# A change to a kernel

A Trainium2 kernel in raw Bass. Each change is traced through the code before it is run; then its result is given, and at the end why.

## The inputs

From the reference program:

~~~python
D_MODEL = 1024
BATCH = 1
SEQ = 128
DEPTH = 2
DEC_BATCH = 1
DEC_SEQ = 512
PAST_LEN = 128
GRID_W = 64
POS_BASE = 10000.0
N_EVEN = (DEPTH + 1) // 2
N_ODD = DEPTH // 2
N_DIR = 2
A_HEADS = 12
A_HEAD_DIM = 64
D_A = A_HEADS * A_HEAD_DIM
DECAY_LORA = 64
AAA_LORA = 64
GATE_LORA = 128
B_GROUPS = 4
B_GROUP_DIM = 64
D_B = B_GROUPS * B_GROUP_DIM
D_C = 512
CONV_WIDTH = 31
D_HEADS = 4
D_HEAD_DIM = 128
D_D = D_HEADS * D_HEAD_DIM
CHUNK = 128
N_EXPERTS = 16
D_EXPERT = 1024
EC_FACTOR = 2
RMS_EPS = 1e-6
LN_EPS = 1e-5
GN_EPS = 64e-5
kernel_name = 'hybrid_rwkv7_fnet_conformer_gmlp_ec_moe_diffusion_step'
~~~

The reference program's inputs, by name, type and shape:

~~~text
x_prompt: float32 [1, 128, 1024]
x_sample: float32 [1, 512, 1024]
state_wkv: float32 [1, 1, 2, 12, 64, 64]
c: float32 [1, 1024]
c_ctx: float32 [1024]
mod_w: float32 [2, 1024, 6144]
mod_b: float32 [2, 6144]
norm_mix: float32 [2, 1024]
norm_ffn: float32 [2, 1024]
final_norm: float32 [1024]
ev_w_in: float32 [1, 1024, 2560]
ev_w_out: float32 [1, 1024, 1024]
ev_mu_rkv: float32 [1, 3, 768]
ev_mu_wag: float32 [1, 3, 1024]
ev_w0: float32 [1, 2, 768]
ev_w1: float32 [1, 2, 1024, 64]
ev_w2: float32 [1, 2, 64, 768]
ev_a0: float32 [1, 2, 768]
ev_a1: float32 [1, 2, 1024, 64]
ev_a2: float32 [1, 2, 64, 768]
ev_g1: float32 [1, 1024, 128]
ev_g2: float32 [1, 128, 768]
ev_k_k: float32 [1, 768]
ev_k_a: float32 [1, 768]
ev_r_k: float32 [1, 12, 64]
ev_gn_w: float32 [1, 768]
ev_gn_b: float32 [1, 768]
od_w_in: float32 [1, 1024, 2048]
od_w_out: float32 [1, 1024, 1024]
od_conv_w: float32 [1, 31, 512]
od_conv_b: float32 [1, 512]
od_cln_g: float32 [1, 512]
od_cln_b: float32 [1, 512]
od_vln_g: float32 [1, 512]
od_vln_b: float32 [1, 512]
od_w_s: float32 [1, 4, 128, 128]
od_b_s: float32 [1, 4, 128]
moe_router: float32 [2, 1024, 16]
moe_router_b: float32 [2, 16]
moe_w_gate: float32 [2, 16, 1024, 1024]
moe_w_up: float32 [2, 16, 1024, 1024]
moe_w_down: float32 [2, 16, 1024, 1024]
~~~

## The kernel

This version passes the check below. Parts that the changes do not touch are left out, as marked.

~~~python
from contextlib import ExitStack, contextmanager
import numpy as np
import concourse.bass as bass
from concourse import mybir
ALU = mybir.AluOpType
ACT = mybir.ActivationFunctionType
AX = mybir.AxisListType
F32 = mybir.dt.float32
F32R = mybir.dt.float32r
U8 = mybir.dt.uint8
U32 = mybir.dt.uint32
P = 128
D = 1024
KC = D // P
NS, NP = 512, 128
T = NS + NP
NT = T // P
ST = NS // P
SEGS = ((0, 0, NS), (1, NS, T))
HP = 6
HD = 64
E = 16
CAPS, CAPP = 2 * NS // E, 2 * NP // E
# ... lines 24 to 26 left out
EXPH = float(np.exp(-0.5))
# ... lines 28 to 30 left out
for _name, _w in (("mod_b", 96), ("norm_mix", 16), ("norm_ffn", 16), ("final", 8), ("mu_wag", 24), ("cond", 16),
                  ("conv_w", 4 * TAPS), ("conv_b", 4), ("cln_g", 4), ("cln_b", 4), ("vln_g", 4), ("vln_b", 4)):
    VEC[_name] = (_n, _n + _w)
    _n += _w
# ... lines 35 to 41 stand in the diff
NKEEP = CST["rsel"][1]
HPV = dict(mu=0, w0=3, a0=5, k_k=7, k_a=8, r_k=9, gn_w=10, gn_b=11)
NHPV = 12
def bcast(ap, axis, n):
    ap = ap.unsqueeze(axis)
    shape = list(ap.shape)
    shape[axis] = n
    return ap.broadcast_to(shape)
def build(nc, t):
    ctx = ExitStack()
    with ctx:
        def sb(name, shape, dt=F32):
            return ctx.enter_context(nc.sbuf_tensor(name, shape, dt))
        lasting, passing = {}, {}
        scope = []
        def sem(name):
            if name.startswith(("slab", "act_done", "dve_done", "pool_done", "sp_done", "pe_done", "swdma")):
                if name not in lasting:
                    lasting[name] = ctx.enter_context(nc.semaphore(name))
                return lasting[name]
            if name not in passing:
                passing[name] = scope[-1].enter_context(nc.semaphore(name))
            return passing[name]
# ... lines 65 to 72 left out
        x = sb("x", [P, KC, T])
        h = sb("h", [P, KC, T])
        vec = sb("vec", [P, NVEC])
        cst = sb("cst", [P, NKEEP])
        mod = sb("mod", [P, 2, 6, KC, 2])
        gain = sb("gain", [P, 4, KC, 2])
        mean1024 = sb("mean1024", [P, P])
        mean512 = sb("mean512", [P, P])
# ... lines 81 to 86 stand in the diff
        def pair(q):
            return psf[:, q * 1024:q * 1024 + T]
        def token_sums(q):
            return ps[:, 2 * q + 1, 384:384 + NT]
        def square_x(act, m):
            act.wait_ge(sem("x_ready"), 1).then_inc(sem("x_ready"), -1)
            if m == 4:
                act.wait_ge(sem("xsq_used"), 1).then_inc(sem("xsq_used"), -1)
            act.activation(h[:, m % 4], x[:, m], ACT.Square).then_inc(sem("xsq_ready"), 1)
        def sum_x(pe, k, q=3):
            pe.wait_ge(sem("xsq_ready"), 4).then_inc(sem("xsq_ready"), -4)
            for a, b in ((0, NS), (NS, T)):
                for i in range(4):
                    last = pe.matmul(pair(q)[32 * i:32 * i + 32, a:b], mean1024[:, 0:32], h[:, i, a:b], start=k == 0, stop=k == 1, tile_position=(0, 32 * i))
            if k == 0:
# ... lines 102 to 107 stand in the diff
        def turn_sums(pe, q=3):
            pe.wait_ge(sem("xsums_copied"), 1).then_inc(sem("xsums_copied"), -1)
            for tt in range(NT):
                last = pe.matmul(token_sums(q)[:, tt:tt + 1], h[:, 4, tt * P:(tt + 1) * P], C("rsel")[:, 0:1], start=True, stop=True)
            return last
        def keep_busy(pe, bank, n):
            for _ in range(n):
                pe.matmul(ps[:, bank, 0:P], ident, ident, start=True, stop=True)
# ... lines 116 to 118 left out
        def C(name):
            lo, hi = CST[name]
            return cst[:, lo:hi] if hi <= NKEEP else work["tables"][:, lo - NKEEP:hi - NKEEP]
# ... lines 122 to 135 left out
        ident = C("ident")
        for name in [f"slab{n}" for n in range(8)] + ["slab_free"] + ["act_done", "dve_done", "pool_done", "sp_done", "pe_done"]:
            sem(name)
        act_done, dve_done, pool_done, sp_done = (sem(e + "_done") for e in ("act", "dve", "pool", "sp"))
        @contextmanager
        def mixer_memory(layer):
            with ExitStack() as mem:
                mix = mem.enter_context(nc.sbuf_tensor(f"mix_{layer}", [P, KC, T], F32))
                lora = mem.enter_context(nc.sbuf_tensor(f"lora_{layer}", [P, 3, T], F32))
                tables = mem.enter_context(nc.sbuf_tensor(f"tables_{layer}", [P, NCST - NKEEP], F32))
                m8 = mem.enter_context(nc.sbuf_tensor(f"m8_{layer}", [P, LEVELS, 2, 2 * HD], U8))
                size = 32416
                area = mem.enter_context(nc.sbuf_tensor(f"wk_{layer}", [P, size], F32))
                work.update(area=area, size=size, mix=mix, lora=lora, tables=tables, m8=m8)
                yield
                work.clear()
        RAW = 6
        @contextmanager
        def expert_memory(layer):
            with ExitStack() as mem:
                def tile(name, shape, dt=F32):
                    work[name] = mem.enter_context(nc.sbuf_tensor(f"{name}_{layer}", shape, dt))
                tile("raw", [P, RAW, 4, D])
# ... lines 159 to 164 stand in the diff
                work.update(area=work["raw"][:, RAW - 1:].rearrange("p a c n -> p (a c n)"), size=4 * D)
                yield
                work.clear()
        def root_rates(act, q=3):
            act.activation(tokstat[:, 0], token_sums(q), ACT.Sqrt, bias=eps[:, 0:1]).then_inc(sem("ms_root"), 1)
        def token_rates(dve):
            dve.wait_ge(sem("ms_root"), 1).then_inc(sem("ms_root"), -1)
            dve.reciprocal(tokstat[:, 1], tokstat[:, 0]).then_inc(sem("rate_ready"), 1)
        def spread_rates(pe):
            pe.wait_ge(sem("rate_ready"), 1).then_inc(sem("rate_ready"), -1)
            for tt in range(NT):
                last = pe.matmul(pair(0)[:, tt * P:(tt + 1) * P], bcast(tokstat[:, 1, tt], 1, P), ident, start=True, stop=True)
            last.then_inc(sem("spread"), 1)
        def scale_x(dve, l, n):
            dve.wait_ge(sem("spread"), 1).then_inc(sem("spread"), -1)
            def prompt(c):
                dve.wait_ge(sem("scaled_d"), 1).then_inc(sem("scaled_d"), -1)
                dve.tensor_scalar(h[:, c, NS:T], h[:, c, NS:T], gain[:, 2 * l + n, c, 1:2], mod[:, l, 3 * n, c, 1:2], ALU.mult, ALU.add).then_inc(sem("h_prompt"), 1)
            for c in range(KC):
                dve.tensor_tensor(h[:, c, 0:NS], x[:, c, 0:NS], pair(0)[:, 0:NS], ALU.mult).then_inc(sem("scaled"), 1)
                dve.tensor_tensor(h[:, c, NS:T], x[:, c, NS:T], pair(0)[:, NS:T], ALU.mult).then_inc(sem("scaled_d"), 1)
                if c:
                    prompt(c - 1)
            prompt(KC - 1)
        def shift_x(act, l, n):
            for c in range(KC):
                act.wait_ge(sem("scaled"), 1).then_inc(sem("scaled"), -1)
                act.activation(h[:, c, 0:NS], h[:, c, 0:NS], ACT.Identity, scale=gain[:, 2 * l + n, c, 0:1], bias=mod[:, l, 3 * n, c, 0:1]).then_inc(sem("h_sample"), 1)
        def norm(l, n, prefetch=None):
            with stage() as block:
                @block.scalar
                def _(act):
                    root_rates(act)
                    if n is not None:
                        shift_x(act, l, n)
                        act.wait_ge(sem("h_sample"), KC).then_inc(sem("h_sample"), -KC)
                @block.tensor
                def _(pe):
# ... lines 203 to 205 left out
                def _(dve):
                    token_rates(dve)
                    if n is not None:
                        scale_x(dve, l, n)
                        dve.wait_ge(sem("h_prompt"), KC).then_inc(sem("h_prompt"), -KC)
# ... lines 211 to 215 left out
                def _(sp):
# ... lines 217 to 228 left out
        def first_weights():
            cv = Carve(PAIR0[0])
# ... lines 231 to 243 left out
        def load_mods(sp, n):
            sp.wait_ge(sem("slab_free"), 1).then_inc(sem("slab_free"), -1)
            l, part, k = n // 12, n // 2 % 6, n % 2
            sp.dma_start(mod_ring()[:, n % RING], t["mod_w"][l, k * 512:(k + 1) * 512, part * D:(part + 1) * D].rearrange("(c p) n -> p c n", p=P)).then_inc(sem(f"slab{n % RING}"), 16)
        def mod_slab(pe, n):
# ... lines 249 to 258 left out
            if final:
                pe.drain().then_inc(sem("rows_ready"), 1)
        def mod_turn(pe, parts, bank=6):
# ... lines 262 to 266 left out
        def copy_rows(act):
            act.wait_ge(sem("rows_ready"), 1).then_inc(sem("rows_ready"), -1)
            act.activation(mod_rows(), psf[:, 6 * 512:8 * 512], ACT.Copy).then_inc(sem("rows_copied"), 1)
        def take_mods(dve, a, b, bank=6):
            dve.wait_ge(sem("mod_done"), 1).then_inc(sem("mod_done"), -1)
            out = mod[:, :, :, :, :].rearrange("p l s j r -> p (l s) j r")[:, a:b]
            bias = V("mod_b").rearrange("p (s j) -> p s j", j=KC)[:, a:b]
            got = ps[:, bank, 0:2 * KC * (b - a)].rearrange("p (j s r) -> p s j r", j=KC, r=2)
# ... lines 275 to 279 left out
        def take_gain(dve, l, n):
            part, g = ((1, "norm_mix"), (4, "norm_ffn"))[n]
# ... lines 282 to 284 left out
        def opening():
            mix, lora = work["mix"], work["lora"]
            cv = Carve()
# ... lines 288 to 291 left out
            cv = Carve(PAIR0[1])
# ... lines 293 to 301 left out
            dft64 = C("dft64")
            halves = ((0, NS), (NS, T))
            SUMS = 2
            with stage() as block:
                @block.sync
                def _(sp):
# ... lines 308 to 310 left out
                    sp.dma_start(work["tables"][:, :], t["cst"][:, NKEEP:]).then_inc(sem("const_in"), 16)
# ... lines 312 to 331 left out
                def _(pool):
# ... lines 333 to 354 left out
                def _(pe):
                    def channels(c):
                        pe.wait_ge(sem("h_sample"), 1).then_inc(sem("h_sample"), -1)
                        pe.wait_ge(sem("h_prompt"), 1).then_inc(sem("h_prompt"), -1)
# ... lines 359 to 419 left out
                def _(act):
                    def done(*names):
                        act.wait_ge(act_done, 1).then_inc(act_done, -1)
                        for name in names:
                            act.sem_inc(sem(name), 1)
# ... lines 425 to 453 left out
                def _(dve):
                    def done(n=1):
                        dve.wait_ge(dve_done, n).then_inc(dve_done, -n)
# ... lines 457 to 460 left out
                        dve.sem_inc(sem("h_prompt"), 1)
# ... lines 462 to 512 left out
        def even_heads():
            mix, lora, wk = work["mix"], work["lora"], work["area"]
# ... lines 515 to 522 left out
            wg = ca(P)
# ... lines 524 to 549 left out
            headones = C("headones")
            eye64 = C("eye64")
            tri = C("tri").rearrange("p (z n) -> p z n", z=2)
# ... lines 553 to 568 left out
            with stage() as block:
                @block.sync
                def _(sp):
# ... lines 572 to 617 left out
                def _(pe):
# ... lines 619 to 878 left out
                def _(act):
                    def done(*names):
                        act.wait_ge(act_done, 1).then_inc(act_done, -1)
                        for name in names:
                            act.sem_inc(sem(name), 1)
# ... lines 884 to 1028 left out
                def _(pool):
# ... lines 1030 to 1033 left out
                    with pool.Fori(0, HP) as i:
                        for s in (K, Q, VV):
                            src, out = raw[:, place[s]], shf[:, place[s]]
# ... lines 1037 to 1052 left out
                def _(dve):
                    def done(n=1):
                        dve.wait_ge(dve_done, n).then_inc(dve_done, -n)
# ... lines 1056 to 1079 left out
                    def shift(s):
                        src, out = raw[:, place[s]], shf[:, place[s]]
# ... lines 1082 to 1184 left out
                    def old_states():
                        dve.wait_ge(sem("state_in"), 16).then_inc(sem("state_in"), -16)
                        for hh in range(2):
                            lo, hi = hh * HD, hh * HD + HD
                            dve.tensor_scalar(s0[lo:hi, 0, 0, lo:hi], stin[lo:hi, 0], ec[lo:hi, 0, 0:1], None, ALU.mult).then_inc(dve_done, 1)
                            dve.tensor_scalar(s0[lo:hi, 1, ST - 1, lo:hi], stin[lo:hi, 1], ec[lo:hi, 1, ST - 1:ST], None, ALU.mult).then_inc(dve_done, 1)
                        dve.tensor_tensor(ecc[:, 0, 1:ST], ec[:, 0, 0:ST - 1], ec[:, 0, 1:ST], ALU.mult).then_inc(dve_done, 1)
                        dve.tensor_tensor(ecc[:, 1, 0:ST - 1], ec[:, 1, 0:ST - 1], ec[:, 1, 1:ST], ALU.mult).then_inc(dve_done, 1)
# ... lines 1193 to 1195 left out
                    def heads(i, following):
                        n = 0
                        for tt in range(NT):
                            for z in range(2):
                                for hh in range(2):
                                    dve.wait_ge(sem("mat_ready"), 1).then_inc(sem("mat_ready"), -1)
                                    dve.tensor_tensor(mat[:, tt, z, hh].rearrange("p k n -> p (k n)"), ps[:, 4 + (n + 2) % 4], tri[:, z], ALU.mult).then_inc(sem("mat_read"), 1)
# ... lines 1203 to 1221 left out
                        def advance(j):
# ... lines 1223 to 1225 left out
                            dve.tensor_tensor(stmp[:, 0:2], ps[:, 4, 0:2 * P].rearrange("p (u n) -> p u n", u=2), cells_of(s0f, j), ALU.add).then_inc(dve_done, 1)
                            done()
                            for z, nx in ((0, j + 1), (1, ST - 2 - j)):
                                dve.scalar_tensor_tensor(s0[:, z, nx], stmp[:, z], ecc[:, z, nx:nx + 1], headones, ALU.mult, ALU.mult).then_inc(dve_done, 1)
                            done(2)
                            dve.sem_inc(sem("s0_ready"), 1)
                            if j == 0:
                                for hh in range(2):
                                    lo, hi = hh * HD, hh * HD + HD
                                    for z in range(2):
                                        dve.tensor_scalar(sout[lo:hi, z], ps[lo:hi, 4, (2 + z) * P + lo:(2 + z) * P + hi], ec[lo:hi, z, ST:ST + 1], None, ALU.mult).then_inc(dve_done, 1)
# ... lines 1237 to 1280 left out
                    shift(Q)
# ... lines 1282 to 1284 left out
                    shift(VV)
# ... lines 1286 to 1291 left out
                        heads(i, True)
                    heads(HP - 1, False)
        def out_proj(l):
# ... lines 1295 to 1300 stand in the diff
                    for m in range(KC):
                        if m < 2:
                            last = out_chunk(pe, m, HP - 1, False, True)
                        else:
                            if m % 2 == 0:
                                pe.wait_ge(sem(f"slab{m // 2}"), 16).then_inc(sem(f"slab{m // 2}"), -16)
                            if m >= 4:
                                pe.wait_ge(sem("out_read"), 2 if m == 4 else 1).then_inc(sem("out_read"), -2 if m == 4 else -1)
# ... lines 1309 to 1320 stand in the diff
                        square_x(act, m)
# ... lines 1322 to 1329 stand in the diff
                        dve.wait_ge(dve_done, 2).then_inc(dve_done, -2)
                        dve.sem_inc(sem("out_read"), 1)
# ... lines 1332 to 1359 stand in the diff
                def _(pool):
                    pool.memset(zero, 0.0).then_inc(pool_done, 1)
                    pool.memset(idx[:, E:], 0).then_inc(pool_done, 1)
                    pool.memset(val[:, E:], 0.0).then_inc(pool_done, 1)
                    pool.memset(left, -1.0).then_inc(pool_done, 1)
                    pool.memset(vi, 0.0).then_inc(pool_done, 1)
# ... lines 1366 to 1407 stand in the diff
                        last = pe.matmul(ps[CAPS:CAP, 4, k * E:(k + 1) * E], vi[32:32 + E, k, 0:CAPP], ident[32:32 + E, 32:32 + E], start=True, stop=True, tile_position=(32, 64))
# ... lines 1409 to 1437 stand in the diff
                    dve.tensor_tensor(lg, lg, bcast(mx, 2, E), ALU.subtract).then_inc(sem("lg_ready"), 1)
                    dve.wait_ge(sem("exp_done"), 1).then_inc(sem("exp_done"), -1)
                    dve.tensor_reduce(mx, aff, AX.X, ALU.add).then_inc(dve_done, 1)
                    done()
                    dve.reciprocal(mx, mx).then_inc(dve_done, 1)
                    done()
                    dve.tensor_tensor(aff, aff, bcast(mx, 2, E), ALU.mult).then_inc(sem("aff_ready"), 1)
                    dve.wait_ge(sem("left_ready"), 1).then_inc(sem("left_ready"), -1)
                    dve.wait_ge(sem("affT_ready"), 1).then_inc(sem("affT_ready"), -1)
                    dve.tensor_copy(left[0:E], ps[0:E, 5]).then_inc(dve_done, 1)
                    dve.tensor_copy(left[32:32 + E, 0:NP], ps[32:32 + E, 6, 0:P]).then_inc(dve_done, 1)
                    done(2)
                    for n in range(CAPS // 8):
                        top = 48 if n < CAPP // 8 else E
# ... lines 1452 to 1459 left out
                    dve.tensor_copy(vi[0:E, 0], pick[0:E]).then_inc(dve_done, 1)
                    dve.tensor_scalar(vi[32:32 + E, 0, 0:CAPP], pick[32:32 + E, 0:CAPP], float(NS), None, ALU.add).then_inc(dve_done, 1)
# ... lines 1462 to 1464 left out
                    dve.tensor_copy(idx[:, 0:E], ps[0:CAP, 4, 0:E]).then_inc(dve_done, 1)
                    dve.tensor_scalar(val[:, 0:E], ps[0:CAP, 4, E:2 * E], 0.5, None, ALU.mult).then_inc(dve_done, 1)
                    done(2)
        def load_raw(sp, l, i, n):
            name, ee = (("moe_w_gate", 0), ("moe_w_up", 0), ("moe_w_gate", 1), ("moe_w_up", 1), ("moe_w_down", 0), ("moe_w_down", 1))[n // 2]
            w = t[name][l].rearrange("(q e) (k c p) n -> q e k p c n", e=2, k=2, p=P)
            src = w[i, ee, n % 2] if isinstance(i, int) else w[bass.ds(i, 1), ee, n % 2].rearrange("a p c n -> p (a c) n")
            sp.dma_start(work["raw"][:, n % RAW], src).then_inc(sem(f"slab{n % RAW}"), 16)
        def experts(l):
# ... lines 1474 to 1496 left out
            with stage() as block:
                @block.sync
                def _(sp):
# ... lines 1500 to 1517 left out
                def _(pool):
                    fetched = [l * (E // 2 + 1) * 16] * 2
                    added = l * E * 16
                    def fetch(ee, e):
                        pool.indirect_dma_start(xtok[:, ee], None, t["hrow"][:, :], bass.IndirectOffsetOnAxis(idx[:, e:e + 1], 0)).then_inc(sem(f"swdma_x{ee}"), 16)
# ... lines 1523 to 1552 left out
                def _(pe):
# ... lines 1554 to 1630 left out
                def _(act):
# ... lines 1632 to 1635 left out
                    def take_y(ee):
# ... lines 1637 to 1640 left out
                        for q in range(4):
                            act.activation(ys[CAPS:CAP, ee, 256 * q:256 * q + 256], ps[32 * q:32 * q + CAPP, bank_of(DOWN, ee) + 1, 0:256], ACT.Copy).then_inc(act_done, 1)
# ... lines 1643 to 1645 left out
                    def tanh_gate(ee):
                        act.wait_ge(sem("acc_ready"), 2).then_inc(sem("acc_ready"), -2)
                        act.activation(th, spread(bank_of(GATE, ee)), ACT.Tanh, scale=0.5).then_inc(sem("tanh_ready"), 1)
                    def copy_hid(ee):
                        act.wait_ge(sem("samples_turned"), 1).then_inc(sem("samples_turned"), -1)
                        act.activation(hid_slots(XS[ee])[0], turned_hid(4 * ee)[0], ACT.Copy).then_inc(sem("hT_ready"), 1)
# ... lines 1652 to 1672 left out
                def _(dve):
                    def two_experts(which):
                        dve.tensor_copy(half, vals[:, which]).then_inc(dve_done, 1)
                        dve.wait_ge(dve_done, 1).then_inc(dve_done, -1)
                        for ee in range(2):
                            dve.wait_ge(sem("tanh_ready"), 1).then_inc(sem("tanh_ready"), -1)
                            dve.scalar_tensor_tensor(th, th, 1.0, spread(bank_of(GATE, ee)), ALU.add, ALU.mult).then_inc(dve_done, 1)
# ... lines 1680 to 1699 left out
                    for m in range(KC):
                        dve.wait_ge(sem("sum_ready"), 1).then_inc(sem("sum_ready"), -1)
                        for r, a, b in SEGS:
                            dve.scalar_tensor_tensor(x[:, m, a:b], pair(m % 3)[:, a:b], mod[:, l, 5, m, r:r + 1], x[:, m, a:b], ALU.mult, ALU.add).then_inc(dve_done, 1)
# ... lines 1704 to 1711 left out
        def odd_mixer():
            PADW = 15
            W = T + 4 * PADW
            WO = W - 2 * PADW
# ... lines 1716 to 1719 left out
            cv = Carve()
            vn = cv(4, T)
            cv = Carve(4 * T + 4 * KC * 512)
# ... lines 1723 to 1731 left out
            cw = cv(4, TAPS)
            half = cv(2, 4)
# ... lines 1734 to 1736 left out
            turned = lambda q: (q + 1) % 3
            place = lambda q: pair(turned(q) if q < 3 else q)
            out_place = lambda m: (2, 0, 1, 3, 2, 0, 1, 2)[m]
            def seg(ap, off):
                return ap[:, 0:NS], ap[:, off:off + NP]
            both = ((0, NS), (NS, T))
            with stage() as block:
                @block.sync
                def _(sp):
# ... lines 1746 to 1751 stand in the diff
                @block.tensor
                def _(pe):
                    reader = []
# ... lines 1755 to 1761 left out
                    def tile(m, by, ready):
                        q = take(by)
                        for a, b in both:
                            for c in range(KC):
                                last = pe.matmul(place(q)[:, a:b], win[:, m // 4, c, m % 4 * P:(m % 4 + 1) * P], h[:, c, a:b], start=c == 0, stop=c == KC - 1)
                        last.then_inc(sem(ready), 1)
                    def mean(c, src, tag):
# ... lines 1769 to 1788 left out
                    keep_busy(pe, 0, 5)
                    spread_rates(pe)
                    pe.wait_ge(sem("slab5"), 16).then_inc(sem("slab5"), -16)
                    first = take("act"), take("act")
                    for c in range(KC):
                        pe.wait_ge(sem("h_sample"), 1).then_inc(sem("h_sample"), -1)
                        pe.wait_ge(sem("h_prompt"), 1).then_inc(sem("h_prompt"), -1)
                        for m, q in zip((B, B + 1), first):
                            for a, b in both:
                                last = pe.matmul(place(q)[:, a:b], win[:, m // 4, c, m % 4 * P:(m % 4 + 1) * P], h[:, c, a:b], start=c == 0, stop=c == KC - 1)
                            if c == KC - 1:
# ... lines 1800 to 1805 stand in the diff
                    tile(V_ + 1, "act", "tile_vu")
                    tile(B + 2, "act", "tile_b")
                    tile(A + 2, "dve", "tile_a")
# ... lines 1809 to 1811 left out
                    vs = lambda c: (vn[:, c, 0:NS], vn[:, c, NS:T])
                    sqs = lambda c: (sq[:, c % 2, 0:NS], sq[:, c % 2, NS:T])
                    for c in range(4):
                        mean(c, vs(c), "v")
# ... lines 1816 to 1863 left out
                            if c == 3:
                                last.then_inc(sem("out_ready"), 1)
                    for m in range(4, KC):
# ... lines 1867 to 1877 stand in the diff
                        act.wait_ge(sem("tile_b"), 1).then_inc(sem("tile_b"), -1)
                        if c >= 2:
                            act.wait_ge(sem("th_used"), 1).then_inc(sem("th_used"), -1)
                        act.activation(th[:, c % 2], place((0, 1, 0, 1)[c]), ACT.Tanh, scale=0.5).then_inc(act_done, 1)
# ... lines 1882 to 1904 left out
                    def roots(tag):
                        act.wait_ge(sem(tag + "sq_used"), 1).then_inc(sem(tag + "sq_used"), -1)
                        act.wait_ge(sem(tag + "sq_mean"), 1).then_inc(sem(tag + "sq_mean"), -1)
                        act.activation(root, place(3), ACT.Sqrt, bias=eps[:, 1:2]).then_inc(act_done, 1)
# ... lines 1909 to 1926 left out
                    for c in range(4):
                        act.wait_ge(sem("v_scaled"), 1).then_inc(sem("v_scaled"), -1)
                        act.activation(vn[:, c], vn[:, c], ACT.Identity, scale=V("vln_g", c, c + 1), bias=V("vln_b", c, c + 1)).then_inc(act_done, 1)
# ... lines 1930 to 1932 left out
                    for k, tts in enumerate(((0, 1), (2, 3), (4,))):
                        act.wait_ge(sem("vtok_ready"), 1).then_inc(sem("vtok_ready"), -1)
                        act.activation(vtok[:, tts[0]:tts[-1] + 1], ps[:, 2 * turned(k):2 * turned(k) + len(tts)], ACT.Copy).then_inc(act_done, 1)
# ... lines 1936 to 1942 left out
                    for c in range(4):
                        act.wait_ge(sem("c_scaled"), 1).then_inc(sem("c_scaled"), -1)
                        act.activation(acc[:, c], acc[:, c], ACT.Identity, scale=half[:, 0, c:c + 1], bias=half[:, 1, c:c + 1]).then_inc(act_done, 1)
# ... lines 1946 to 1957 left out
                def _(pool):
# ... lines 1959 to 1962 left out
                def _(dve):
                    token_rates(dve)
                    scale_x(dve, 1, 0)
                    dve.tensor_scalar(cw, V("conv_w").rearrange("p (c k) -> p c k", c=4), 0.5, None, ALU.mult).then_inc(dve_done, 1)
                    dve.tensor_scalar(half[:, 0], V("cln_g"), 0.5, None, ALU.mult).then_inc(dve_done, 1)
                    dve.tensor_scalar(half[:, 1], V("cln_b"), 0.5, None, ALU.mult).then_inc(dve_done, 1)
# ... lines 1969 to 1974 stand in the diff
                        if c == 3:
                            dve.sem_inc(sem("ab_done"), 1)
                        dve.wait_ge(sem("th_ready"), 1).then_inc(sem("th_ready"), -1)
                        for (a, b), s in zip(both, seg(xp[:, c, PADW:W - PADW], OFF)):
                            dve.scalar_tensor_tensor(s, th[:, c % 2, a:b], 1.0, place((2, 0, 1, 2)[c])[:, a:b], ALU.add, ALU.mult).then_inc(dve_done, 1)
# ... lines 1980 to 1982 left out
                    def taps(c, first, last):
                        for k in range(first, last):
                            src = xp[:, c, k:k + WO]
# ... lines 1986 to 1988 left out
                            if k == 0:
                                dve.tensor_scalar(to, src, cw[:, c, 0:1], V("conv_b", c, c + 1), ALU.mult, ALU.add).then_inc(sem("tap"), 1)
                            elif k == 1:
                                dve.tensor_scalar(to, src, cw[:, c, 1:2], None, ALU.mult).then_inc(sem("tap"), 1)
                            else:
                                dve.scalar_tensor_tensor(to, src, cw[:, c, k:k + 1], to, ALU.mult, ALU.add).then_inc(sem("tap"), 1)
                        if last == TAPS:
                            dve.wait_ge(sem("tap"), 2).then_inc(sem("tap"), -2)
                            dve.tensor_tensor(acc[:, c], acc[:, c], acc2, ALU.add).then_inc(dve_done, 1)
# ... lines 1998 to 2007 left out
                    def inverse(tag):
                        dve.wait_ge(sem(tag + "_root"), 1).then_inc(sem(tag + "_root"), -1)
                        dve.reciprocal(rp, root).then_inc(dve_done, 1)
                        dve.wait_ge(dve_done, 1).then_inc(dve_done, -1)
                    def scale(dst, tag, c):
# ... lines 2013 to 2023 left out
                    def mix_c(c):
                        dve.wait_ge(sem("tho_ready"), 1).then_inc(sem("tho_ready"), -1)
                        for (a, b), s in zip(both, cd(c)):
                            dve.scalar_tensor_tensor(mix[:, c, a:b], tho[:, c % 2, a:b], 1.0, s, ALU.add, ALU.mult).then_inc(dve_done, 1)
                        dve.wait_ge(dve_done, 2).then_inc(dve_done, -2)
                        dve.sem_inc(sem("tho_used"), 1)
                        dve.sem_inc(sem("mix_ready"), 1)
                    vd = lambda c: (vn[:, c, 0:NS], vn[:, c, NS:T])
# ... lines 2032 to 2037 stand in the diff
                    taps(3, 0, 18)
                    inverse("v")
                    for c in range(4):
                        scale(vd, "v", c)
# ... lines 2042 to 2048 left out
                    for c in range(4):
                        scale(cd, "c", c)
                    for c in range(4):
                        mix_c(c)
                    for m in range(KC):
                        dve.wait_ge(sem("out_ready"), 1).then_inc(sem("out_ready"), -1)
                        for r, a, b in SEGS:
                            dve.scalar_tensor_tensor(x[:, m, a:b], place(out_place(m))[:, a:b], mod[:, 1, 2, m, r:r + 1], x[:, m, a:b], ALU.mult, ALU.add).then_inc(dve_done, 1)
# ... lines 2057 to 2077 left out
def _constants():
    p = np.arange(P)
    cst = np.zeros((P, NCST), np.float32)
    def put(name, a):
        lo, hi = CST[name]
# ... lines 2083 to 2089 stand in the diff
    put("dft64", np.concatenate([np.kron(two, np.cos(ang)), np.kron(two, -np.sin(ang))], axis=1))
    freq = (1.0 / (np.float32(10000.0) ** (np.arange(256, dtype=np.float32) / np.float32(256)))).astype(np.float32)
    ar = (freq[:, None] * np.arange(8, dtype=np.float32)[None]).astype(np.float32)
    ac = (freq[:, None] * np.arange(64, dtype=np.float32)[None]).astype(np.float32)
    row = np.concatenate([np.sin(ar), np.cos(ar)]).reshape(4, P, 8).transpose(1, 0, 2)
    col = np.concatenate([np.sin(ac), np.cos(ac)]).reshape(4, P, 64).transpose(1, 0, 2)
    put("posrow", row)
    put("poscol", col)
    s, t = p[:, None], p[None, :]
    tri = np.stack([np.concatenate([s < t, s <= t] * 2, axis=1), np.concatenate([s > t, s >= t] * 2, axis=1)], axis=1)
    put("tri", tri)
    put("eye64", np.tile(np.eye(HD), (2, 1)))
    put("sel", np.tile(np.eye(32)[:, 0:20], (4, 1)))
# ... lines 2103 to 2112 left out
        both = np.stack([np.cos(a), np.sin(a)], axis=1) / np.sqrt(n * 64.0)
# ... lines 2114 to 2116 left out
def kernel(**inputs):
# ... lines 2118 to 2150 left out
    t["hrow"] = nc.dram_tensor("hrow", (T, D), F32).ap()
# ... lines 2152 to 2158 left out
~~~

## The check

Each version is built for the chip and then run in the instruction-level simulator with its race detector on. The run must end, and the outputs must be finite and agree with the reference within bounds. A version can fail by a data race, a semaphore race, a deadlock, NaN or inf, wrong values, a read of memory that it has not written, or a refusal by the build. The simulator fills memory that was never written with NaN and refuses most reads of bytes that still belong to an earlier tile.

## Change 1, to the kernel above

~~~diff
--- before.py
+++ after.py
@@ -35,7 +35,7 @@
 NVEC = _n
 CST = {}
 _n = 0
-for _name, _w in (("ident", 128), ("headones", 128), ("rsel", 16), ("dft64", 256), ("posrow", 32), ("poscol", 256), ("tri", 1024), ("eye64", 64), ("sel", 20)):
+for _name, _w in (("ident", 128), ("headones", 128), ("rsel", E + 1), ("dft64", 256), ("posrow", 32), ("poscol", 256), ("tri", 1024), ("eye64", 64), ("sel", 20)):
     CST[_name] = (_n, _n + _w)
     _n += _w
 NCST = _n
@@ -81,6 +81,7 @@
         ones = sb("ones", [P, P])
         eps = sb("eps", [P, 3])
         tokstat = sb("tokstat", [P, 2, NT])
+        route_bias = sb("route_bias", [P, NT, E])
         work = {}
         ps = ctx.enter_context(nc.psum_tensor("ps", [P, 8, 512], F32))
         psf = ps[:, :, :].rearrange("p b n -> p (b n)")
@@ -102,6 +103,75 @@
                 last.then_inc(sem("xsq_used"), 1)
             else:
                 pe.drain().then_inc(sem("xsums_ready"), 1)
+        def routing_weights():
+            tables = work["tables"]
+            return tables[:, 0:KC * 64].rearrange("p (c r e) -> p c r e", c=KC, r=2), tables[:, KC * 64:KC * 64 + 32]
+        def routing_scratch():
+            flat = work["lora"][:, :, :].rearrange("p s n -> p (s n)")
+            return (flat[:, 0:KC * E].rearrange("p (c e) -> p c e", c=KC), flat[:, 128:128 + E],
+                    flat[:, 256:512].rearrange("p (r e c) -> p r e c", r=2, e=E), flat[:, 512:512 + 2 * E].rearrange("p (r e) -> p r e", r=2))
+        def load_router(sp, l):
+            wr, br, _, _ = routing_scratch()
+            sp.dma_start(wr, t["router"][l].rearrange("(c p) n -> p c n", p=P)).then_inc(sem("wr_in"), 16)
+            sp.dma_start(br, t["router_b"][l]).then_inc(sem("wr_in"), 16)
+        def fold_router(dve, l):
+            wr, br, parts, shifted = routing_scratch()
+            wg, mean = routing_weights()
+            dve.memset(work["tables"][:, 0:KC * 64 + 32], 0.0).then_inc(dve_done, 1)
+            dve.wait_ge(dve_done, 1).then_inc(dve_done, -1)
+            dve.memset(mean[:, E:], 1.0 / D).then_inc(dve_done, 1)
+            dve.wait_ge(sem("wr_in"), 32).then_inc(sem("wr_in"), -32)
+            for r in range(2):
+                dve.tensor_tensor(wg[:, :, r, 0:E], wr, bcast(gain[:, 2 * l + 1, :, r], 2, E), ALU.mult).then_inc(dve_done, 1)
+                dve.tensor_tensor(parts[:, r], wr.rearrange("p c e -> p e c"), bcast(mod[:, l, 3, :, r], 1, E), ALU.mult).then_inc(dve_done, 1)
+            dve.wait_ge(dve_done, 5).then_inc(dve_done, -5)
+            dve.tensor_reduce(shifted, parts, AX.X, ALU.add).then_inc(sem("wr_folded"), 1)
+        def sum_router(pe):
+            pe.wait_ge(sem("wr_folded"), 1).then_inc(sem("wr_folded"), -1)
+            pe.matmul(ps[:, 7, 256:256 + 2 * E], ones[:, :], routing_scratch()[3].rearrange("p r e -> p (r e)"), start=True, stop=True).then_inc(sem("bias_summed"), 1)
+        def keep_route_bias(dve):
+            got = ps[:, 7, 256:256 + 2 * E].rearrange("p (r e) -> p r e", r=2)
+            br = routing_scratch()[1]
+            dve.wait_ge(sem("bias_summed"), 1).then_inc(sem("bias_summed"), -1)
+            dve.tensor_tensor(route_bias[:, 0:ST], bcast(got[:, 0], 1, ST), bcast(br, 1, ST), ALU.add).then_inc(dve_done, 1)
+            dve.tensor_tensor(route_bias[:, ST], got[:, 1], br, ALU.add).then_inc(dve_done, 1)
+            dve.wait_ge(dve_done, 2).then_inc(dve_done, -2)
+        def route_sums():
+            return ps[:, 7, 384:384 + NT * (E + 1)].rearrange("p (t e) -> p t e", t=NT)
+        def route_add(pe, i, w, src, seg, start=False, stop=False):
+            a, b = seg
+            return pe.matmul(pair(3)[32 * i:32 * i + 32, a:b], w, src[:, a:b], start=start, stop=stop, tile_position=(0, 32 * i))
+        def sum_and_route_first(pe):
+            wg, mean = routing_weights()
+            pe.wait_ge(sem("xsq_ready"), 4).then_inc(sem("xsq_ready"), -4)
+            for r, a, b in SEGS:
+                for i in range(4):
+                    last = route_add(pe, i, mean, h[:, i], (a, b), start=True)
+            last.then_inc(sem("xsq_used"), 1)
+            for r, a, b in SEGS:
+                for i in range(4):
+                    route_add(pe, i, wg[:, i, r], x[:, i], (a, b), stop=i == 3 and r == 1)
+        def sum_and_route_next(pe):
+            wg, mean = routing_weights()
+            pe.wait_ge(sem("xsq_ready"), 3).then_inc(sem("xsq_ready"), -3)
+            for r, a, b in SEGS:
+                for i in range(3):
+                    route_add(pe, i, mean, h[:, i], (a, b))
+            for r, a, b in SEGS:
+                for i in range(3):
+                    route_add(pe, i, wg[:, 4 + i, r], x[:, 4 + i], (a, b), stop=(i, r) not in ((0, 0), (1, 1), (2, 1)))
+        def sum_and_route_last(pe):
+            wg, mean = routing_weights()
+            pe.wait_ge(sem("xsq_ready"), 1).then_inc(sem("xsq_ready"), -1)
+            route_add(pe, 0, wg[:, 7, 0], x[:, 7], (0, NS), stop=True)
+            route_add(pe, 3, mean, h[:, 3], (0, NS), stop=True)
+            route_add(pe, 1, wg[:, 7, 1], x[:, 7], (NS, T), stop=True)
+            route_add(pe, 2, mean, h[:, 3], (NS, T), stop=True)
+            pe.drain().then_inc(sem("xsums_ready"), 1)
+        def turn_route(pe):
+            pe.wait_ge(sem("xsums_copied"), 1).then_inc(sem("xsums_copied"), -1)
+            for tt in range(NT):
+                pe.matmul(route_sums()[:, tt], h[:, 4, tt * P:(tt + 1) * P], C("rsel"), start=True, stop=True)
         def copy_sums(act, q=3):
             act.wait_ge(sem("xsums_ready"), 1).then_inc(sem("xsums_ready"), -1)
             act.activation(h[:, 4], pair(q), ACT.Copy).then_inc(sem("xsums_copied"), 1)
@@ -159,6 +229,8 @@
                 tile("xs0", [P, KC, CAPS + 32])
                 tile("xs1", [P, KC, CAPS + 32])
                 tile("rows", [P, NT, D])
+                tile("diag", [P, 2, KC, P])
+                tile("shift", [P, 2, D])
                 tile("idx", [CAP, E + 2], U32)
                 tile("pick", [48, CAPS], U32)
                 tile("val", [CAP, E + 2])
@@ -1295,6 +1367,7 @@
             with stage() as block:
                 @block.sync
                 def _(sp):
+                    load_router(sp, l)
                     sp.dma_start(x[:, :, :], t["xsave"].rearrange("(c p) n -> p c n", p=P)).then_inc(sem("x_back"), 16)
                 @block.tensor
                 def _(pe):
@@ -1309,12 +1382,14 @@
                             for c in range(KC):
                                 last = out_chunk(pe, m, c, c == 0, c == KC - 1)
                         last.then_inc(sem("out_ready"), 1)
+                        if m == 4:
+                            sum_router(pe)
                         if m == KC - 2:
-                            sum_x(pe, 0)
+                            sum_and_route_first(pe)
+                    sum_and_route_next(pe)
                     pe.wait_ge(sem("out_read"), 3).then_inc(sem("out_read"), -3)
-                    keep_busy(pe, 0, 6)
-                    sum_x(pe, 1)
-                    turn_sums(pe)
+                    sum_and_route_last(pe)
+                    turn_route(pe)
                 @block.scalar
                 def _(act):
                     for m in range(KC):
@@ -1322,8 +1397,11 @@
                     copy_sums(act)
                 @block.vector
                 def _(dve):
+                    fold_router(dve, l)
                     dve.wait_ge(sem("x_back"), 16).then_inc(sem("x_back"), -16)
                     for m in range(KC):
+                        if m == 5:
+                            keep_route_bias(dve)
                         dve.wait_ge(sem("out_ready"), 1).then_inc(sem("out_ready"), -1)
                         for r, a, b in SEGS:
                             dve.scalar_tensor_tensor(x[:, m, a:b], pair(OUT_AT[m])[:, a:b], mod[:, l, 2, m, r:r + 1], x[:, m, a:b], ALU.mult, ALU.add).then_inc(dve_done, 1)
@@ -1332,28 +1410,25 @@
                         dve.sem_inc(sem("x_ready"), 1)
         def norm_route(l, prefetch):
             idx, val, pick, hrow = work["idx"], work["val"], work["pick"], work["rows"]
+            diag, shift = work["diag"], work["shift"]
             cv = Carve()
-            wr = cv(KC, E)
-            br = cv(E)
             aff = cv(NT, E)
             lg = cv(NT, E)
             mx = cv(NT)
+            warm = cv(1)
             left = cv(NS, parts=48)
             vi = cv(2, CAPS, parts=48)
             m8v = vi[:, 1]
-            part = cv(T)
             zero = cv(D)
             with stage() as block:
                 @block.sync
                 def _(sp):
-                    sp.dma_start(wr, t["router"][l].rearrange("(c p) n -> p c n", p=P)).then_inc(sem("wr_in"), 16)
-                    sp.dma_start(br, t["router_b"][l]).then_inc(sem("br_in"), 16)
                     prefetch(sp)
                     sp.wait_ge(sem("zero_ready"), 1).then_inc(sem("zero_ready"), -1)
                     for tt in range(NT):
                         sp.dma_start(t["ysum"][tt * P:(tt + 1) * P, :], zero).then_inc(sem("rows_out"), 16)
                     for tt in range(NT):
-                        sp.wait_ge(sem("hrow_ready"), 2).then_inc(sem("hrow_ready"), -2)
+                        sp.wait_ge(sem("hrow_ready"), 1).then_inc(sem("hrow_ready"), -1)
                         sp.dma_start(t["hrow"][tt * P:(tt + 1) * P, :], hrow[:, tt]).then_inc(sem("rows_out"), 16)
                     sp.wait_ge(sem("rows_out"), 32 * NT).then_inc(sem("rows_out"), -32 * NT)
                 @block.gpsimd
@@ -1366,42 +1441,35 @@
                     pool.wait_ge(pool_done, 5).then_inc(pool_done, -5)
                     pool.sem_inc(sem("zero_ready"), 1)
                     pool.sem_inc(sem("left_ready"), 1)
+                    for r in range(2):
+                        pool.tensor_tensor(diag[:, r], bcast(ident, 1, KC), bcast(gain[:, 2 * l + 1, :, r], 2, P), ALU.mult).then_inc(sem("diag_ready"), 1)
+                    pool.wait_ge(sem("shift_kept"), 4).then_inc(sem("shift_kept"), -4)
+                    for tt in range(NT):
+                        pool.wait_ge(sem("hrow_scaled"), 2).then_inc(sem("hrow_scaled"), -2)
+                        pool.tensor_tensor(hrow[:, tt], hrow[:, tt], shift[:, tt // ST], ALU.add).then_inc(sem("hrow_ready"), 1)
                 @block.tensor
                 def _(pe):
-                    keep_busy(pe, 0, 5)
-                    spread_rates(pe)
-                    keep_busy(pe, 5, 8)
-                    pe.wait_ge(sem("wr_in"), 16).then_inc(sem("wr_in"), -16)
-                    pe.wait_ge(sem("part_zero"), 1).then_inc(sem("part_zero"), -1)
-                    for c in range(KC):
-                        q = c % 4
-                        pe.wait_ge(sem("h_sample"), 1).then_inc(sem("h_sample"), -1)
-                        pe.wait_ge(sem("h_prompt"), 1).then_inc(sem("h_prompt"), -1)
-                        for a, b in ((0, NS), (NS, T)):
-                            pe.matmul(pair(1)[32 * q:32 * q + E, a:b], wr[:, c], h[:, c, a:b], start=c < 4, stop=c >= 4, tile_position=(0, 32 * q))
-                    pe.drain().then_inc(sem("part_ready"), 1)
-                    keep_busy(pe, 5, 3)
-                    pe.wait_ge(sem("part_copied"), 1).then_inc(sem("part_copied"), -1)
-                    for tt in range(NT):
-                        last = pe.matmul(ps[:, 4, tt * E:(tt + 1) * E], part[:, tt * P:(tt + 1) * P], C("rsel"), start=True, stop=True)
-                    last.then_inc(sem("logits_ready"), 1)
-                    def turn_h(n):
-                        if n >= 4:
-                            pe.wait_ge(sem("hrow_read"), 1).then_inc(sem("hrow_read"), -1)
+                    def turn_shift(n):
                         for k in range(4):
-                            tt, c = n // 2, 4 * (n % 2) + k
-                            last = pe.transpose(ps[:, n % 4, k * P:(k + 1) * P], h[:, c, tt * P:(tt + 1) * P], ident)
-                        last.then_inc(sem("htok_ready"), 1)
+                            last = pe.matmul(ps[:, n, k * P:(k + 1) * P], bcast(mod[:, l, 3, 4 * (n % 2) + k, n // 2], 1, P), ident, start=True, stop=True)
+                        last.then_inc(sem("turned"), 1)
+                    def turn_x(n):
+                        tt = n // 2
+                        pe.wait_ge(sem("turned_read"), 1).then_inc(sem("turned_read"), -1)
+                        for k in range(4):
+                            c = 4 * (n % 2) + k
+                            last = pe.matmul(ps[:, n % 4, k * P:(k + 1) * P], x[:, c, tt * P:(tt + 1) * P], diag[:, tt // ST, c], start=True, stop=True)
+                        last.then_inc(sem("turned"), 1)
                     for n in range(4):
-                        turn_h(n)
-                    keep_busy(pe, 5, 8)
+                        turn_shift(n)
                     pe.wait_ge(sem("aff_ready"), 1).then_inc(sem("aff_ready"), -1)
                     for tt in range(ST):
                         pe.transpose(ps[0:E, 5, tt * P:(tt + 1) * P], aff[:, tt], ident)
                     pe.matmul(ps[32:32 + E, 6, 0:P], aff[:, ST], ident, start=True, stop=True, tile_position=(0, 32)).then_inc(sem("affT_ready"), 1)
-                    for n in range(4, 10):
-                        turn_h(n)
-                    pe.wait_ge(sem("hrow_read"), 4).then_inc(sem("hrow_read"), -4)
+                    pe.wait_ge(sem("diag_ready"), 2).then_inc(sem("diag_ready"), -2)
+                    for n in range(10):
+                        turn_x(n)
+                    pe.wait_ge(sem("turned_read"), 4).then_inc(sem("turned_read"), -4)
                     pe.wait_ge(sem("picked"), 1).then_inc(sem("picked"), -1)
                     for k in range(2):
                         pe.transpose(ps[0:CAPS, 4, k * E:(k + 1) * E], vi[0:E, k], ident[0:E, 0:E])
@@ -1409,29 +1477,32 @@
                     last.then_inc(sem("chosen_ready"), 1)
                 @block.scalar
                 def _(act):
-                    root_rates(act)
-                    shift_x(act, l, 1)
-                    act.wait_ge(sem("part_ready"), 1).then_inc(sem("part_ready"), -1)
-                    act.activation(part, pair(1), ACT.Copy).then_inc(sem("part_copied"), 1)
+                    act.activation(tokstat[:, 0], route_sums()[:, :, E], ACT.Sqrt, bias=eps[:, 0:1]).then_inc(sem("ms_root"), 1)
+                    act.activation(warm, eps[:, 0:1], ACT.Exp)
+                    act.wait_ge(sem("lg_ready"), 1).then_inc(sem("lg_ready"), -1)
+                    act.activation(aff, lg, ACT.Exp).then_inc(sem("exp_done"), 1)
+                    for n in range(4):
+                        act.wait_ge(sem("turned"), 1).then_inc(sem("turned"), -1)
+                        act.activation(shift[:, n // 2, 512 * (n % 2):512 * (n % 2) + 512], ps[:, n], ACT.Copy).then_inc(act_done, 1)
+                        act.wait_ge(act_done, 1).then_inc(act_done, -1)
+                        act.sem_inc(sem("turned_read"), 1)
+                        act.sem_inc(sem("shift_kept"), 1)
                     for n in range(10):
-                        act.wait_ge(sem("htok_ready"), 1).then_inc(sem("htok_ready"), -1)
-                        act.activation(hrow[:, n // 2, 512 * (n % 2):512 * (n % 2) + 512], ps[:, n % 4], ACT.Copy).then_inc(act_done, 1)
+                        act.wait_ge(sem("turned"), 1).then_inc(sem("turned"), -1)
+                        act.activation(hrow[:, n // 2, 512 * (n % 2):512 * (n % 2) + 512], ps[:, n % 4], ACT.Identity, scale=tokstat[:, 1, n // 2:n // 2 + 1]).then_inc(act_done, 1)
                         act.wait_ge(act_done, 1).then_inc(act_done, -1)
-                        act.sem_inc(sem("hrow_read"), 1)
-                        act.sem_inc(sem("hrow_ready"), 1)
-                        if n == 0:
-                            act.wait_ge(sem("lg_ready"), 1).then_inc(sem("lg_ready"), -1)
-                            act.activation(aff, lg, ACT.Exp).then_inc(sem("exp_done"), 1)
+                        act.sem_inc(sem("turned_read"), 1)
+                        act.sem_inc(sem("hrow_scaled"), 1)
                 @block.vector
                 def _(dve):
                     def done(n=1):
                         dve.wait_ge(dve_done, n).then_inc(dve_done, -n)
-                    dve.memset(pair(1), 0.0).then_inc(sem("part_zero"), 1)
-                    token_rates(dve)
-                    scale_x(dve, l, 1)
-                    dve.wait_ge(sem("br_in"), 16).then_inc(sem("br_in"), -16)
-                    dve.wait_ge(sem("logits_ready"), 1).then_inc(sem("logits_ready"), -1)
-                    dve.tensor_tensor(lg, ps[:, 4, 0:NT * E].rearrange("p (t e) -> p t e", t=NT), bcast(br, 1, NT), ALU.add).then_inc(dve_done, 1)
+                    dve.wait_ge(sem("ms_root"), 1).then_inc(sem("ms_root"), -1)
+                    dve.reciprocal(tokstat[:, 1], tokstat[:, 0]).then_inc(dve_done, 1)
+                    done()
+                    dve.tensor_tensor(lg, route_sums()[:, :, 0:E], bcast(tokstat[:, 1], 2, E), ALU.mult).then_inc(dve_done, 1)
+                    done()
+                    dve.tensor_tensor(lg, lg, route_bias[:, :, :], ALU.add).then_inc(dve_done, 1)
                     done()
                     dve.tensor_reduce(mx, lg, AX.X, ALU.max).then_inc(dve_done, 1)
                     done()
@@ -1746,6 +1817,7 @@
                     load_odd(sp)
                     sp.dma_start(ws, t["ws"].rearrange("p (h n) -> p h n", h=4)).then_inc(sem("ws_in"), 16)
                     sp.dma_start(bs, t["bs"].rearrange("a (h n) -> a h n", h=4)).then_inc(sem("ws_in"), 16)
+                    load_router(sp, 1)
                     sp.wait_ge(sem("ab_done"), 1).then_inc(sem("ab_done"), -1)
                     for q in range(4):
                         sp.dma_start(wout[:, q], t["od_w_out"][:, q * 256:(q + 1) * 256].rearrange("(c p) n -> p c n", p=P)).then_inc(sem("wout_in"), 16)
@@ -1800,6 +1872,7 @@
                                 last.then_inc(sem("tile_b"), 1)
                     pe.wait_ge(sem("slab4"), 16).then_inc(sem("slab4"), -16)
                     tile(A, "dve", "tile_a")
+                    sum_router(pe)
                     tile(A + 1, "dve", "tile_a")
                     pe.wait_ge(sem("slab7"), 16).then_inc(sem("slab7"), -16)
                     tile(V_, "act", "tile_vu")
@@ -1867,11 +1940,12 @@
                         n = 2 if m == KC - 1 else 1
                         pe.wait_ge(sem("dve_read"), n).then_inc(sem("dve_read"), -n)
                         if m == KC - 1:
-                            sum_x(pe, 0)
+                            sum_and_route_first(pe)
                         out(m, out_place(m), (4, 5, 6, 7, 0, 1, 2, 3), True).then_inc(sem("out_ready"), 1)
+                    sum_and_route_next(pe)
                     pe.wait_ge(sem("dve_read"), 3).then_inc(sem("dve_read"), -3)
-                    sum_x(pe, 1)
-                    turn_sums(pe)
+                    sum_and_route_last(pe)
+                    turn_route(pe)
                 @block.scalar
                 def _(act):
                     def tanh_b(c):
@@ -1969,6 +2043,7 @@
                     dve.memset(acc, 0.0).then_inc(dve_done, 1)
                     dve.wait_ge(dve_done, 4).then_inc(dve_done, -4)
                     dve.sem_inc(sem("half_ready"), 1)
+                    fold_router(dve, 1)
                     dve.wait_ge(sem("xp_zero"), 1).then_inc(sem("xp_zero"), -1)
                     def prep(c):
                         dve.wait_ge(sem("tile_a"), 1).then_inc(sem("tile_a"), -1)
@@ -2032,6 +2107,8 @@
                     cd = lambda c: seg(acc[:, c], OFF)
                     for c in range(3):
                         prep(c)
+                        if c == 0:
+                            keep_route_bias(dve)
                         taps(c, 0, TAPS)
                     centre(vd, "v")
                     prep(3)
@@ -2083,7 +2160,7 @@
         cst[:, lo:hi] = np.asarray(a, np.float32).reshape(P, hi - lo)
     put("ident", np.eye(P))
     put("headones", (p[:, None] // HD == p[None, :] // HD))
-    put("rsel", np.tile(np.eye(32)[:, 0:E], (4, 1)))
+    put("rsel", np.tile(np.eye(32)[:, 0:E + 1], (4, 1)))
     m = np.arange(64)
     ang = 2 * np.pi * ((m[:, None] * m[None, :]) % 64) / 64
     two = np.eye(2)
~~~

### Trace

1. The hunks, in order.
- `rsel` widens from 16 to E+1 = 17 columns; `CST` offsets and `NKEEP` move by one.
- `route_bias` [P, NT, E] is new and lasting.
- New helpers use `tables`, `lora`, PSUM banks 6 and 7, and `wr_in`, `wr_folded`, `bias_summed`, `xsq_ready`, `xsq_used`.
- Expert memory gains `diag` and `shift`.
- `out_proj` loads and folds the router, sums the bias at m == 4, reads it at m == 5, and replaces `sum_x`/`turn_sums` by the routed forms.
- `norm_route` drops `wr`, `br`, `part`, `scale_x`, `spread_rates`; rows now come from `diag` matmuls, an ACT scale and a Pool add, over banks 0 to 3.
- `odd_mixer` gets the same helpers at its own points.
- `_constants` fills 17 columns of `rsel`.

2. `rsel`. `np.tile(np.eye(32)[:, 0:E + 1], (4, 1))` is 128 x 17, matching the slot. `turn_sums` still takes column 0, right for `mean1024`, whose 32 columns serve as equal ones. `tables` keeps its width: 256+32+256+1024+64+20 = 1652 floats; the helpers use 8*64+32 = 544.

3. Fold counts. The first memset gives `dve_done` 1, waited. Then the `mean[:, E:]` memset gives 1 and two trips give 2 each: 5, matching `dve.wait_ge(dve_done, 5)`. Two DMAs give `wr_in` 32, waited in full. `lora` spans 0:128, 128:144, 256:512, 512:544, disjoint and inside 1920. Shapes: `wr` transposed is [P,16,8], `mod` broadcast on axis 1 is [P,16,8]; `gain` broadcast on axis 2 is [P,8,16]. In `out_proj` nothing printed reads `tables` or `lora` besides these helpers. Lines of `odd_mixer` that might use them are left out.

4. Algebra. The logit should be rate * x·(gain*W) + shift·W + b. `wg` holds gain*W, `ones` sums `shifted` over partitions, `route_bias` takes r = 0 for four tiles and r = 1 for tile 4. `lg` is sums times `tokstat[:, 1]` plus `route_bias`. Column 16 of the turned sums adds row 16 of each quadrant, where `mean` is 1/D. Values agree.

5. Accumulation in `pair(3)`. Segment 0 is bank 6, segment 1 is bank 7 columns 0:128. The first call starts each quadrant i with `mean`, h[i], then adds `wg` x[i]. Middle call: i = 0..2, `mean` on squares 4..6, `wg` on x[4..6]. Last: `wg` x[7] into quadrant 0 (segment 0) and 1 (segment 1), `mean` h[3] into quadrants 3 and 2. Eight terms of each kind per segment. Stops: (3,1) closes first; (1,0), (2,0), (0,1) close in the middle; (0,0), (3,0), (1,1), (2,1) last. Each closes once, on its final write. The Trainium skill's PSUM page clears bits per bank and quadrant, so different quadrants do not damage one another.

6. Square counts. ACT gives `xsq_ready` eight times; waits take 4, 3, 1. Square 4 waits `xsq_used`, raised by the last mean matmul, so h[0..3] are read before reuse. h[3] gets square 7, and the last call waits for it. `out_read`: 2+1+1+1+3 = 8. Matches.

7. Does `sum_router` hit a live output in bank 7? `OUT_AT` is left out. Its target must be free, and m = 4 waits two reads, m = 5 and 6 one more each. Places such as (3,2,0,1,2,0,1,2) fit those waits, with pair 3 read by then; the unseen table decides.

8. Is the bias read ordered with the next write of bank 7? DVE reads columns 256:288 after finishing m = 4. PE reaches `sum_and_route_first` at m = 6, having consumed four `out_read`s (m = 0..3) and four squares (x 0..3). Neither implies the bias read, so no semaphore orders it against a write to bank 7 columns 0:128. The bytes differ; `start=True` clears bits, not data. The skill's PSUM page makes simultaneous access to one bank and quadrant an error. In time: `out_ready` for m = 4 precedes two full PE chunks of 16 matmuls, while DVE has one 640-column update and the tiny bias adds. Overlap needs DVE delayed past all of chunk 6. The exposure is real but narrow, and stays open.

9. Odd layer. `sum_router` follows tile A; `keep_route_bias` follows prep(0). PE before it has passed `spread_rates`, which needs `rate_ready`, so ACT's bank 7 read is over. The mean groups in `place(3)` come after further tiles; a ring of three slots would make a later tile wait for prep(1)'s read, which follows the bias read on DVE, though `take` is left out. The SP load stands before the `ab_done` wait and tile A before `sum_router`, so no printed cycle appears.

10. `turn_route` writes bank 7 columns 384:469, within 512, after `xsums_copied`. Next stage, ACT reads column 16 and raises `ms_root`; DVE reads bank 7 only after it. No collision there.

11. `norm_route` counts. `turned`: 4+10, ACT waits 14. `turned_read`: 14 raised, ten waited singly plus 4. turn_x(0) writes bank 0 after one read, turn_x(4) bank 0 after five, turn_x(9) bank 1 after ten: right bank each time. `shift_kept` 4, `diag_ready` 2, `hrow_scaled` 10 in pairs, `hrow_ready` 5. ACT's shift copies follow exp; exp needs only DVE's `lg`; PE's `aff_ready` needs exp. No cycle. Pool touches SBUF only, and each core reads its own partitions of `hrow`.

12. Row values. `bcast(mod)` against `ident` gives the shift on every token row; x.T times `diag` gives x*gain; ACT scales by a [P,1] token rate, finished before `lg_ready`. `warm` is written and read by nobody.

13. Space. The expert side adds 16384 bytes; its printed tiles come to 141712, plus about 47 KB lasting, well under 208 KiB. The mixer side: mix 20480, lora 7680, tables 6608, area 129664, x and h 40960, smaller tensors about 4 KB, giving about 209.4 KB before `vec` and `m8`, against about 212,800. `vec` has at least 320 columns (1280 bytes); `LEVELS` and lines 65 to 72 are left out. Growth is 324 bytes. An exact total cannot be formed; some risk remains.

14. Weighing. Values, counts and accumulation close. Two soft spots remain: step 8's same-bank, different-byte access, ordered by two chunks of PE work rather than a semaphore, and step 13's tight space. Neither is certain. The riskiest new access is `keep_route_bias` in `out_proj`; its producer is closed by `dve.wait_ge(sem("bias_summed"), 1)`, and its bytes are not overwritten by the following group. The forecast leans to a pass, with a bank conflict as the leading alternative.

Verdict before the run: it passes the check (chance of passing: 60 in 100).

### Result

The version failed with a data race.

~~~text
PsumBankConflict: PSUM bank conflict (core 0): PE WRITE(ps) and the earlier DVE READ(ps) both use PSUM bank 7, partitions 0-31, and nothing orders them: the earlier instruction is DVE instruction #974 and engine PE is only synchronized with DVE instructions through #970.
Prior Instruction I-10551 : DVE TensorTensor out=[dt.float32@route_bias_set+64:[[80, 128], [1, 16]]] in=[dt.float32@ps_set+3856:[[4096, 128], [1, 16]], dt.float32@lora_0_set+128:[[1920, 128], [1, 16]]] op=AluOpType.add  update:S[dve_done]++1
Current Instruction I-10430 :  PE Matmult out=[dt.float32@ps_set+3584:[[4096, 32], [1, 128]]] in=[dt.float32@h_set+512:[[5120, 128], [1, 128]], dt.float32@tables_0_set+512:[[1652, 128], [1, 32]]] start_tensor_calc=True stop_tensor_calc=False tile_size=(128, 32) tile_position=(0, 0) 
~~~

## Trying a fix

Step 8 found this fault. DVE #974 is `keep_route_bias`'s second add, reading bank 7 at +3856; PE's `mean` matmul of `sum_and_route_first` writes +3584, same bank and quadrant. PE knows DVE only through #970, so the added calls need a DVE-to-PE semaphore.

~~~diff
--- before.py
+++ after.py
@@ -137,4 +137,5 @@
             dve.tensor_tensor(route_bias[:, ST], got[:, 1], br, ALU.add).then_inc(dve_done, 1)
             dve.wait_ge(dve_done, 2).then_inc(dve_done, -2)
+            dve.sem_inc(sem("bias_kept"), 1)
         def route_sums():
             return ps[:, 7, 384:384 + NT * (E + 1)].rearrange("p (t e) -> p t e", t=NT)
@@ -144,4 +145,5 @@
         def sum_and_route_first(pe):
             wg, mean = routing_weights()
+            pe.wait_ge(sem("bias_kept"), 1).then_inc(sem("bias_kept"), -1)
             pe.wait_ge(sem("xsq_ready"), 4).then_inc(sem("xsq_ready"), -4)
             for r, a, b in SEGS:
~~~

`bias_kept` rises once per mixer, after both bias reads complete, and is taken once before the routed group writes bank 7. DVE's reads need only `sum_router`, which PE has issued earlier, so no cycle appears; both layers share the helpers. One semaphore is added and no memory. What remains is a fault hidden behind this one: left-out odd-mixer uses of `lora` or `tables`, or a later count. A pass is likelier than not. Chance of passing: 72 in 100.

The patched version passed the check.

The run confirms that the patched version passes the check with both layers in it; it was not run on a chip. The patch cures the fault in `out_proj`. In `odd_mixer` no run tested the wait alone, and it may add nothing there. PE gives up starting the routed sums before the bias is read.

The forecast says "DVE's reads need only `sum_router`". The read also stands behind `out_ready` for m = 0 to 4, or behind `prep(0)`'s `tile_a` and `th_ready` in the odd mixer.

## Why change 1 failed

The deciding rule is in the message, and the Trainium skill's PSUM page agrees: engines collide by bank and quadrant, whatever the columns. Before the change DVE read no bias from PSUM in the mixer stages, and the `out_read` and `dve_read` counts reported its reads of output chunks to PE. `keep_route_bias` added a read in `out_proj` that none of the counts taken before `sum_and_route_first` covered: PE had taken four `out_read`s, for m = 0 to 3, and the first one that DVE raises after the bias read is that for m = 5.

On a chip, an overlap in time would raise `PSUM_COLLISION` and spoil data; whether this timing overlaps is not run.

The trace in hindsight. Step 8 found the exact place and stated that "no semaphore orders it against a write to bank 7 columns 0:128". It then set elapsed PE work against that gap and called it "narrow". Step 14 repeated the error by counting in the access's favour that "its bytes are not overwritten". Neither argument is an ordering. The check asks for one, and the PSUM page cited in step 8 says that different addresses in a bank and quadrant still collide. The closing line that step 14 names, `dve.wait_ge(sem("bias_summed"), 1)`, orders the PE write before the DVE read, not the read before the next PE write.

Step 13's space worry did not materialise: the failing version reached simulation, and the patched version keeps the same allocations and passes.

To carry over. When a change parks a small result in a PSUM bank that another engine reads and TensorE later rewrites, look for a semaphore, or a chain of them, that orders that read before the next write in the same bank and quadrant. The same holds for any other pair of accesses by two different engines there. Disjoint columns or much intervening work do not replace it.
